# Hybrid transformer block: attention, state-space and pooling mixing, then gated feed-forward

A Trainium2 kernel in raw Bass, and a series of changes to it. Each change is traced through the code, then its result is given.

One block of engine programs runs on the sync, tensor, scalar, vector and GpSimd queues, and explicit semaphores order them against one another. Each loaded matmul operand that needs precision is split into a high part on ScalarE (`hi`) and a remainder on VectorE or GpSimd (`lo`), and `three` adds the three large products in PSUM. An attention loop of `NSTEP` steps comes first, then a barrier (`meet`), then the list `TASKS`, which shares four PSUM bank pairs through `d_full` and `d_free`. The branch results land in `mh` and `ml`, `out_rows` projects them, and VectorE and ScalarE normalise the rows that TensorE turns back. Gate and feed-forward column tiles follow, and a second normalisation ends the kernel.

## The inputs

The reference program's inputs, by name, type and shape:

~~~text
x: float32 [1, 1024, 1024]
p: float32 [1, 1, 1024, 256]
w_in: float32 [1, 1024, 2694]
pool_w: float32 [1, 4, 64, 64]
pool_scale: float32 [1, 256]
ssd_conv_w: float32 [1, 4, 896]
ssd_conv_b: float32 [1, 896]
ssd_dt_bias: float32 [1, 6]
ssd_a_log: float32 [1, 6]
ssd_d: float32 [1, 6]
ssd_norm_w: float32 [1, 384]
w_out: float32 [1, 1024, 1024]
ln1_g: float32 [1, 1024]
ln1_b: float32 [1, 1024]
ffn_w_up: float32 [1, 1024, 5632]
ffn_conv_w: float32 [1, 3, 5632]
ffn_conv_b: float32 [1, 5632]
ffn_w_down: float32 [1, 2816, 1024]
ln2_g: float32 [1, 1024]
ln2_b: float32 [1, 1024]
ple_w_gate: float32 [1, 1024, 1024]
ple_w_proj: float32 [1, 256, 1024]
~~~

## The kernel

This version passes the check below. Parts that the changes do not touch are left out, as marked.

~~~python
from contextlib import ExitStack
import numpy as np
import concourse.bass as bass
from concourse import mybir
F32 = mybir.dt.float32
F32R = mybir.dt.float32r
I32 = mybir.dt.int32
SIGN = -2 ** 31
ALU = mybir.AluOpType
ACT = mybir.ActivationFunctionType
P = 128
D = 1024
S = 1024
HALF = 512
KT = D // P
MT = S // P
HEAD = 64
POOL_W = 256
SSD_W = 384
SSD_HEADS = 6
STATE = 128
CONV = 4
FF = 2816
FF_TILES = FF // P
PER_CHUNK = 2
CHUNKS = FF_TILES // PER_CHUNK
FF_CONV = 3
PLE_TILES = 2
ALPHA = 2.0 ** 0.25
LN_EPS = 1e-5
RMS_EPS = 1e-6
SCALE = HEAD ** -0.5
PAIRS = 3
BIG = 3.0e38
NEG = -3.0e4
COL_Z = POOL_W
COL_XBC = COL_Z + SSD_W
COL_DT = COL_XBC + SSD_W + 4 * STATE
COL_Q = COL_DT + SSD_HEADS
COL_K = COL_Q + 384
COL_V = COL_K + 384
H_TILES = ["x0", "x1", "x2", "B0", "B1", "C0", "C1", "z0", "z1", "z2", "p0", "p1"]
WINDOWS = [["v1", "q1", "k1", "x0", "x1", "x2"], ["v2", "q2", "k2", "B0", "B1", "C0"],
           ["dt", "C1", "z0", "z1", "z2", "p0", "p1"]]
IN_TILES = ["v0", "q0", "k0"] + [t for w in WINDOWS for t in w]
IN_COLS = {"q": COL_Q, "k": COL_K, "v": COL_V, "x": COL_XBC, "B": COL_XBC + SSD_W,
           "C": COL_XBC + SSD_W + 2 * STATE, "z": COL_Z, "p": 0}
TURNED = ["v0", "v1", "v2", "dt"]
UNITS = [("in", 0), ("in", 1)] + [("x", i) for i in range(KT)] + [("in", i) for i in range(2, len(IN_TILES))]
OUT_ORDER = [5, 6, 7, 0, 1, 3, 2, 4]
# ... lines 51 to 57 left out
UNIT = {u: n for n, u in enumerate(UNITS)}
RAWS = 2
RINGS = 3
RING_OF = {}
# ... lines 62 to 65 left out
TABLES = ["ident", "ones", "tri_le", "mask_lt", "cap_lt", "cap_le", "neg_ge", "neg_lt",
          "pool_cnt", "rms_0", "rms_1", "rms_2", "from_first", "from_last"]
STEPS = [(g, qh, kb, hd) for g in range(PAIRS) for qh in range(2)
         for kb in range(4 * qh + 3, -1, -1) for hd in range(2)]
NSTEP = len(STEPS)
PER_PAIR = NSTEP // PAIRS
def first_col(n):
    _, qh, kb, _ = STEPS[n]
    return max(0, P * kb - HALF * qh)
def on_diagonal(n):
    _, qh, kb, _ = STEPS[n]
    return kb >= 4 * qh
def ple_item(kind, j):
    return (2 * j if j > 1 else j) + (0 if kind == "gate" else 1 if j > 1 else 2)
def raw_place(n):
    return n if n < UNIT[("x", 0)] else n - KT
# ... lines 82 to 110 left out
PROLOGUE, BY_STEP = projection_plan()
PLACE = {}
for _it in PROLOGUE + [x[0] for s in BY_STEP for x in s]:
    PLACE[(_it[1], _it[2]) if _it[0] != "turn" else ("turn%d" % _it[1], _it[2])] = _it[3]
DONE_AT = [[it for it, part, parts in s if part == parts - 1] for s in BY_STEP]
STARTS = {}
# ... lines 117 to 120 left out
SPLIT_AT = {}
for _r in range(5, len(IN_TILES)):
    SPLIT_AT.setdefault(STARTS[_r - 2] + 1, []).append(_r)
CONV_AT = [26, 31, 36, 50, 54, 58, 63]
DT_AT = 57
SUMS_AT = 2 + next(s for s, d in enumerate(DONE_AT) if any(it[0] == "sums" for it in d))
BY_RING = {r: n for n, r in RING_OF.items()}
QK_ORDER = [(it[1], it[2]) for it in PROLOGUE + [i for d in DONE_AT for i in d]
            if it[0] == "tile" and it[1][0] in "qk"]
TASKS = ["xt0", "xt1", "bt0", "bt1", "xt2", "xt3", "st0", "st1", "st2", "st3", "cb0", "cb1", "cu0", "cu1",
         "cu2", "cu3", "yy0", "cu4", "cu5", "yy1", "po0", "po1", "yy2", "rm0", "sp0", "sp2"]
TAIL = TASKS.index("rm0")
def task_place(name):
    pairs = [t % 4 if t < TAIL else 2 + (t - TAIL) % 2 for t in range(len(TASKS))]
    t = TASKS.index(name)
    return pairs[t], pairs[:t].count(pairs[t])
DTN = MT * SSD_HEADS
PARAM_SIZES = {"conv_w": 28, "conv_b": 7, "pool_scale": 2, "pool_inv": 2, "ssd_d": 3, "norm_w": 3, "dt_bias": DTN,
               "a_log": DTN, "ln1_g": KT, "ln1_b": KT, "ff_w": 3 * 2 * FF_TILES, "ff_b": 2 * FF_TILES}
PARAMS, N_PARAMS = {}, 0
# ... lines 141 to 143 left out
def build(nc, ctx, a, out):
    kb = 1024
    top = [2 * kb]
    def put(name, shape, dt=F32, at=None):
        size = -(-4 * int(np.prod(shape[1:])) // 32) * 32
        if at is None:
            at = top[0]
            top[0] += size
        assert at + size <= 229368, (name, at, size)
        return nc.alloc_sbuf_tensor_at(name, shape, dt, offset=at)
    def sem(name):
        return ctx.enter_context(nc.semaphore(name))
# ... lines 156 to 175 left out
    def over(name, shape, first, dt=F32, of=0):
        assert first + (4 * int(np.prod(shape[1:])) + of * kb) / (4 * kb) <= 28, name
        return put(name, shape, dt, slot0 + (4 * first + of) * kb)
# ... lines 179 to 222 left out
    ps = ctx.enter_context(nc.psum_tensor("ps", [P, 8, HALF], F32))
    def two(i):
        return ps[:, 2 * i:2 * i + 2, :].rearrange("p b n -> p (b n)")
    def table(name):
        return tab[:, TABLES.index(name), :]
    def param(name, i=0, n=1):
        c = PARAMS[name] + i
        return par[:, c:c + n]
# ... lines 231 to 252 left out
    arg_done, wexp_done, wt_done = sem("arg_done"), sem("wexp_done"), sem("wt_done")
    xdt_done = sem("xdt_done")
    xw_done = sem("xw_done")
    hg_done, sq_done, nrm_done = sem("hg_done"), sem("sq_done"), sem("nrm_done")
    var_done, sqrt_done = sem("var_done"), sem("sqrt_done")
    rms_done = sem("rms_done")
    mixh = sem("mix_hi_done")
    ssd_split = sem("ssd_split")
    sb_split = sem("sb_split")
    pool_sum = sem("pool_sum")
    pool_scaled = sem("pool_scaled")
    pooled = sem("pooled")
    x_in, y_full, y_read, v_eps, v_sqrt = sem("x_in"), sem("y_full"), sem("y_read"), sem("v_eps"), sem("v_sqrt")
    y_norm, t_full, x1_done, x1_split = sem("y_norm"), sem("t_full"), sem("x1_done"), sem("x1_split")
    u_full, u_free, sig_done = sem("u_full"), sem("u_free"), sem("sig_done")
    tap_ff, tap_mid, silu_ff, prod_mid, h_done = (
        sem("tap_ff"), sem("tap_mid"), sem("silu_ff"), sem("prod_mid"), sem("h_done"))
    dn_full, dn_added = sem("dn_full"), sem("dn_added")
    ln_in, o_full, o_eps, o_sqrt, o_aff, o_nrm, o_gain, o_bias = (
        sem("ln_in"), sem("o_full"), sem("o_eps"), sem("o_sqrt"), sem("o_aff"), sem("o_nrm"), sem("o_gain"),
        sem("o_bias"))
    stored = [sem("stored%d" % i) for i in range(4)]
    def meet(eng, k):
        eng.drain().then_inc(barrier, 1)
        eng.wait_ge(barrier, 4 * k)
    def wait_evacuated(eng, p):
        eng.wait_ge(p_free[p % 2], p // 2 + 1)
    def bank_of(p):
        return ps[:, p if p < 4 else p % 2, :]
    def unit_place(n, lo):
        kind, i = UNITS[n]
        if kind == "x":
            return (xl if lo else xh)[:, i, :]
        if kind == "out":
            return (ol if lo else oh)[i][:, :]
        if kind == "p":
            return (pl if lo else ph)[:, i, :]
        if kind == "proj":
            return (pwl if lo else pwh)[:, i, :]
        return (wl if lo else wh)[:, RING_OF[n] % RINGS, :]
    def wait_ring_free(eng, n, it=0):
        if n not in RING_OF or RING_OF[n] < RINGS:
            return
        kind, i = UNITS[BY_RING[RING_OF[n] - RINGS]]
        if kind == "in":
            eng.wait_ge(p_full, PLACE[(IN_TILES[i], 1)] + 1)
        elif kind == "gate":
            eng.wait_ge(u_full, ple_item("gate", i) + 1)
        elif kind == "up":
            eng.wait_ge(u_full, 2 * KT + i + 1 + 4 * it)
        else:
            eng.wait_ge(dn_full, 16 * (i // 2 + 1) + 16 * it)
    def unit_raw(n):
        return stage[:, UNITS[n][1], :] if UNITS[n][0] == "x" else raw[:, n % RAWS, :]
    def hi(n, it=0):
        if UNITS[n][0] == "x":
            nc.scalar.wait_ge(x_raw[UNITS[n][1]], 16)
        else:
            nc.scalar.wait_ge(raw_in[n % RAWS], 16 * (raw_place(n) // RAWS + 1) + 16 * 6 // RAWS * it)
        wait_ring_free(nc.scalar, n, it)
        nc.scalar.activation(unit_place(n, False), unit_raw(n), ACT.Copy).then_inc(hi_done, 1)
    def lo(n, it=0, eng=nc.vector):
        eng.wait_ge(hi_done, n + 1 + 6 * it)
        eng.tensor_tensor(unit_place(n, True), unit_raw(n), unit_place(n, False).bitcast(F32),
                                ALU.subtract).then_inc(split_done, 1)
    def per_head(row, c):
        return sm[:, row, c * SSD_HEADS:(c + 1) * SSD_HEADS].unsqueeze(2).broadcast_to([P, SSD_HEADS, HEAD])
    def heads(ap):
        return ap.rearrange("p (h d) -> p h d", h=SSD_HEADS)
    block = ctx.enter_context(nc.Block())
    @block.sync
    def _(eng):
        def unit_source(n):
            kind, i = UNITS[n]
            return a["u_" + kind][i]
        def load(n):
            if raw_place(n) >= RAWS:
                eng.wait_ge(split_done, n - RAWS + 1 if raw_place(n) >= 2 * RAWS else n - KT - RAWS + 1)
            eng.dma_start(raw[:, n % RAWS, :], unit_source(n)).then_inc(raw_in[n % RAWS], 16)
        def load_x(i):
            eng.dma_start(stage[:, i, :], unit_source(UNIT[("x", i)])).then_inc(x_raw[i], 16)
# ... lines 334 to 372 left out
    def _(eng):
        mm = nc.tensor.matmul
        def three(dst, w_hi, w_lo, x_hi, x_lo, first, last):
            mm(dst, w_hi, x_hi, start=first, stop=False)
            mm(dst, w_hi, x_lo, start=False, stop=False)
            return mm(dst, w_lo, x_hi, start=False, stop=last)
# ... lines 379 to 421 left out
        def suffix(n):
            hd, c0 = STEPS[n][3], first_col(n)
            first = STEPS[n][2] == 4 * STEPS[n][1] + 3
            eng.wait_ge(lo_done, n + 1)
            dst = ps[:, 4 + hd, c0:]
            mm(dst, neg_ge[:, :], sph[:, n % 3, c0:], start=first, stop=False, skip_group_check=True)
            mm(dst, neg_ge[:, :], spl[:, n % 3, c0:], start=False, stop=True,
               skip_group_check=True).then_inc(tri_full, 1)
# ... lines 430 to 473 left out
        def bank_pair(name):
            pair, before = task_place(name)
            if before and name[:2] == "sp":
                eng.wait_ge(var_done, 1)
            elif before:
                eng.wait_ge(d_free[pair], before)
            return two(pair)
        def turn(dst, src):
            return nc.tensor.transpose(dst, src, table("ident"))
        def evacuated(name):
            pair, before = task_place(name)
            eng.wait_ge(d_free[pair], before + 1)
        def out_rows(m, kts):
            if kts[0] == OUT_ORDER[0] and m < 2:
                pairs = [task_place(name) for name in TASKS]
                eng.wait_ge(d_free[m], max(b + 1 for q, b in pairs if q == m))
                eng.wait_ge(sb_split, 3)
            t = slice(m * P, (m + 1) * P)
            for kt in kts:
                eng.wait_ge(split_done, UNIT[("out", kt)] + 1)
                if kt < 2:
                    evacuated("po%d" % kt)
                elif kt < 5:
                    eng.wait_ge(ssd_split, (3, 2, 4).index(kt) + 1)
                for h in range(2):
                    c = slice(h * HALF, (h + 1) * HALF)
                    last = three(two(m % 2)[:, c], mh[:, kt, t], ml[:, kt, t], oh[kt][:, c], ol[kt][:, c],
                                 kt == OUT_ORDER[0], kt == OUT_ORDER[-1])
            return last
        for name in TASKS:
# ... lines 504 to 512 left out
            elif kind == "st":
                eng.wait_ge(xw_done, 2 * (i + 1))
                evacuated("bt1")
            elif kind == "yy":
                eng.wait_ge(wt_done, 2 * (i + 1))
                evacuated("st3")
            elif kind == "po":
                eng.wait_ge(pooled, 2)
            elif kind == "rm":
                eng.wait_ge(sq_done, 2)
            elif kind == "sp":
                if i == 0:
                    out_rows(1, (5, 6, 7))
                    for kt in (0, 1):
                        for m in range(2):
                            out_rows(m, (kt,))
            dst = bank_pair(name)
            if kind == "cu":
                for c in range(MT):
# ... lines 532 to 556 left out
                        r = slice(HEAD * hd, HEAD * hd + HEAD)
                        f = slice((2 * i + hd) * HEAD, (2 * i + hd + 1) * HEAD)
                        mm(dst[r, t], xdt[:, c, f], wt[i % 2][:, hd, t], start=True, stop=False)
                        last = mm(dst[r, t], hs[:, c, f], ce[i % 2][:, hd, t], start=False, stop=True)
            elif kind == "po":
                for h in range(2):
                    s_ = slice(h * HALF, (h + 1) * HALF)
                    last = mm(dst[:, s_], pool_w[:, i, :], ht[:, 10 + i, s_], start=True, stop=True)
            elif kind == "rm":
                for j in range(3):
                    if j == 2:
                        out_rows(0, (5, 6, 7))
                        eng.wait_ge(sq_done, 3)
                    for h in range(2):
                        s_ = slice(h * HALF, (h + 1) * HALF)
                        last = mm(dst[:, s_], table("rms_%d" % j), cv[:, 3 + j, s_], start=j == 0, stop=j == 2)
            elif kind == "sp":
                for h in range(2):
                    s_ = slice(h * HALF, (h + 1) * HALF)
                    if i == 0:
                        eng.wait_ge(rms_done, h + 1)
                    last = mm(dst[:, s_], table("from_last" if i else "from_first"), tmp[:, s_],
                              start=True, stop=True)
            last.then_inc(d_full, 1)
        for kt in OUT_ORDER[5:]:
            for m in range(2):
                last = out_rows(m, (kt,))
                if kt == OUT_ORDER[-1]:
                    last.then_inc(y_full, 1)
        def back(m):
            eng.wait_ge(y_norm, m + 1)
            if m >= 2:
                eng.wait_ge(x1_done, m - 1)
            dst = two(2 + m % 2)
            for kt in range(KT):
                last = turn(dst[:, kt * P:(kt + 1) * P], yn[:, m % 2, kt * P:(kt + 1) * P])
            last.then_inc(t_full, 1)
        for m in range(2, MT):
            eng.wait_ge(y_read, m - 1)
            out_rows(m, OUT_ORDER).then_inc(y_full, 1)
            back(m - 2)
        back(MT - 2)
        def column_tile(item, slot, n, it=0, halves=(0, 1)):
            eng.wait_ge(split_done, n + 1 + 6 * it)
            for h in halves:
                s_ = slice(h * HALF, (h + 1) * HALF)
                for kt in range(KT):
                    c = slice(kt * P, (kt + 1) * P)
                    last = three(two(item % 2)[:, s_], wh[:, slot, c], wl[:, slot, c], mh[:, kt, s_], ml[:, kt, s_],
                                 kt == 0, kt == KT - 1)
            if 1 in halves:
                last.then_inc(u_full, 1)
        def gate_item(j, halves=(0, 1)):
            n = UNIT[("gate", j)]
            column_tile(ple_item("gate", j), RING_OF[n] % RINGS, n, 0, halves)
        def proj_item(j):
            dst = two(ple_item("proj", j) % 2)
            c = slice(j * P, (j + 1) * P)
            for h in range(2):
                s_ = slice(h * HALF, (h + 1) * HALF)
                for i in range(PLE_TILES):
                    last = three(dst[:, s_], pwh[:, i, c], pwl[:, i, c], ph[:, i, s_], pl[:, i, s_],
                                 i == 0, i == PLE_TILES - 1)
            last.then_inc(u_full, 1)
        eng.wait_ge(x1_split, MT // 2)
        gate_item(0, (0,))
        back(MT - 1)
        eng.wait_ge(y_read, MT)
        gate_item(1, (0,))
        eng.wait_ge(x1_split, MT)
        gate_item(0, (1,))
        gate_item(1, (1,))
        eng.wait_ge(split_done, UNIT[("proj", 1)] + 1)
        for j in range(2):
            eng.wait_ge(sig_done, j + 1)
# ... lines 632 to 640 left out
        def up(t, n, it=0):
            if t == 0:
                eng.wait_ge(sig_done, KT)
            else:
                eng.wait_ge(u_free, 2 * KT + t - 1 + 4 * it)
            column_tile(2 * KT + t, RING_OF[n] % RINGS, n, it)
        def turn_back(m):
            if m in (0, MT // 2):
                eng.wait_ge(dn_added, 16 * (CHUNKS - 1) + 8 + 8 * (m // 4))
            if m == 0:
                eng.wait_ge(u_free, 2 * KT + 4 * CHUNKS)
            elif m >= 2:
                eng.wait_ge(o_nrm, m - 1)
            for kt in range(KT):
                last = turn(two(m % 2)[:, kt * P:(kt + 1) * P], acc[:, kt, m * P:(m + 1) * P])
            last.then_inc(o_full, 1)
        def down(n, d, it=0, by_half=False):
            hi_, lo_ = (h2h, h2l) if by_half else (hh, hl)
            def part(k, i, first, last):
                j, h = (k % 8, k // 8) if by_half else (k // 2, k % 2)
                s_, c = slice(h * HALF, (h + 1) * HALF), slice(j * P, (j + 1) * P)
                slot = (RING_OF[n] + i) % RINGS
                return three(ps[:, 4 + k % 4, :], wh[:, slot, c], wl[:, slot, c], hi_[:, i, s_], lo_[:, i, s_],
                             first, last)
            if by_half:
                eng.wait_ge(split_done, n + 1)
                eng.wait_ge(h_done, d // 8 + 2)
                for k in range(4):
# ... lines 669 to 683 left out
        def chunk(c, n, it=0):
            up(4 * c, n, it)
            down(n + 1, 16 * (c - 1), it)
            for t in (1, 2, 3):
                up(4 * c + t, n + 2 + t, it)
# ... lines 689 to 699 left out
    def _(eng):
# ... lines 701 to 738 left out
        for n in range(-2, NSTEP + 1):
# ... lines 740 to 749 left out
            if 0 <= n + 2 < NSTEP:
                k, c0 = n + 2, first_col(n + 2)
                eng.wait_ge(z_full, k + 1)
                if k >= 3:
                    eng.wait_ge(u_done, k - 2)
                act(zs[:, k % 3, c0:], ps[:, 2 + k % 2, c0:], ACT.Copy, scale=SCALE).then_inc(zs_done, 1)
            for it in (DONE_AT[n - 1] if 1 <= n <= NSTEP else []):
                evacuate(it)
            for r in SPLIT_AT.get(n, []):
                hi(UNIT[("in", r)])
            if n in CONV_AT:
# ... lines 761 to 765 left out
                act(cv[:, j, :], ht[:, j, :], ACT.Identity, scale=param("conv_w", 4 * j + 3),
                    bias=param("conv_b", j)).then_inc(tap_done, 1)
            if n == DT_AT + 1:
                eng.wait_ge(dt_v, 1)
                act(sm[:, 2, :], sm[:, 1, :], ACT.Exp).then_inc(dt_a, 1)
                eng.wait_ge(dt_a, 1)
                act(sm[:, 2, :], sm[:, 2, :], ACT.Ln, bias=1.0)
                act(sm[:, 4, :], param("a_log", 0, DTN), ACT.Exp).then_inc(dt_a, 1)
            if n == SUMS_AT:
                eng.wait_ge(decay_done, 1)
                act(sm[:, 8, :], sm[:, 8, :], ACT.Exp).then_inc(dt_a, 1)
                act(sm[:, 9, :], sm[:, 7, :], ACT.Exp).then_inc(dt_a, 1)
            if n >= 1 and STEPS[n - 1][2] == 0 and STEPS[n - 1][3] == 1:
                g, q_half = STEPS[n - 1][:2]
                eng.wait_ge(av_done, n)
                act(sb[:, g, q_half * HALF:(q_half + 1) * HALF], ps[:, 6 + q_half, :],
                    ACT.Copy).then_inc(o_out, 1)
            if n == NSTEP - 1:
                eng.wait_ge(conv_done, 7)
# ... lines 785 to 787 left out
        def task(name):
            eng.wait_ge(d_full, TASKS.index(name) + 1)
            pair = task_place(name)[0]
            return two(pair), d_free[pair]
        for j in (3, 4):
            act(cv[:, j, :], cv[:, j, :], ACT.Silu).then_inc(silu_done, 1)
        for g in range(2):
            src, free = task("bt%d" % g)
            act(bn[:, g, :, :].rearrange("p m n -> p (m n)"), src, ACT.Copy).then_inc(free, 1)
        for j in (5, 6):
            act(cv[:, j, :], cv[:, j, :], ACT.Silu).then_inc(silu_done, 1)
        for j in range(3):
            act(ht[:, 7 + j, :], ht[:, 7 + j, :], ACT.Silu).then_inc(silu_done, 1)
        for g in range(2):
            src, free = task("cb%d" % g)
            act(cb[:, g, :], src, ACT.Copy).then_inc(free, 1)
        def exponents(h):
            eng.wait_ge(arg_done, h + 1)
            if h >= 4:
                eng.wait_ge(d_full, TASKS.index("yy0") + 1)
            elif h >= 2:
                eng.wait_ge(sb_split, 3)
                eng.wait_ge(d_full, TASKS.index("st3") + 1)
            act(wt[h // 2 % 2][:, h % 2, :], tmp[:, :], ACT.Exp).then_inc(wexp_done, 1)
            src, free = task("cu%d" % h)
            act(ce[h // 2 % 2][:, h % 2, :], src, ACT.Exp).then_inc(free, 1)
        def squared(i):
            eng.wait_ge(hg_done, i + 1)
            act(cv[:, 3 + i, :], cv[:, i, :], ACT.Square).then_inc(sq_done, 1)
        nc.scalar.preload_act_table_set("natural_log_exp_and_others")
        def pool_mean(i):
            eng.wait_ge(pool_sum, i + 1)
            for src, rows in ((pa, slice(0, HEAD)), (pb, slice(HEAD, P))):
                inv = par[rows, PARAMS["pool_inv"] + i:PARAMS["pool_inv"] + i + 1]
                last = act(pb[rows, :], src[rows, :], ACT.Copy, scale=inv)
            last.then_inc(pool_scaled, 1)
        pool_mean(0)
        for h in range(SSD_HEADS):
            exponents(h)
            if h == 2:
                pool_mean(1)
        squared(0)
        eng.wait_ge(d_full, TASKS.index("yy1") + 1)
        hi(UNIT[("out", 5)])
        hi(UNIT[("out", 6)])
        for k in range(2):
            src, free = task("po%d" % k)
            act(mh[:, k, :], src, ACT.Copy, scale=param("pool_scale", k)).then_inc(mixh, 1)
        squared(1)
        hi(UNIT[("out", 7)])
        squared(2)
        nc.scalar.preload_act_table(ACT.Sqrt)
        for k in (0, 1):
            hi(UNIT[("out", k)])
        eng.wait_ge(var_done, 1)
        act(tmp[:, :], tmp[:, :], ACT.Sqrt).then_inc(sqrt_done, 1)
        for k, unit in enumerate(OUT_ORDER[5:]):
            hi(UNIT[("out", unit)])
            i = (1, 0, 2)[k]
            eng.wait_ge(nrm_done, k + 1)
            act(mh[:, 2 + i, :], cv[:, i, :], ACT.Copy).then_inc(mixh, 1)
        def gain_bias(m):
            eng.wait_ge(t_full, m + 1)
            for kt in range(KT):
                last = act(acc[:, kt, m * P:(m + 1) * P], two(2 + m % 2)[:, kt * P:(kt + 1) * P], ACT.Identity,
                           scale=param("ln1_g", kt), bias=param("ln1_b", kt))
            last.then_inc(x1_done, 1)
        hi(UNIT[("gate", 0)])
        hi(UNIT[("gate", 1)])
        for m in range(MT):
            eng.wait_ge(v_eps, m + 1)
            act(st[:, m, 15:16], st[:, m, 14:15], ACT.Sqrt).then_inc(v_sqrt, 1)
            if m >= 2:
                gain_bias(m - 2)
        gain_bias(MT - 2)
        for i in range(PLE_TILES):
            hi(UNIT[("p", i)])
        gain_bias(MT - 1)
        for i in range(PLE_TILES):
            hi(UNIT[("proj", i)])
        hi(UNIT[("gate", 2)])
        for j in range(KT):
            item = ple_item("gate", j)
            eng.wait_ge(u_full, item + 1)
# ... lines 872 to 875 left out
        def tap(c, t, it=0):
            item = 2 * KT + 4 * c + t
            eng.wait_ge(u_full, item + 1 + 4 * it)
            if c or t >= 2:
                eng.wait_ge(h_done, 2 * c + t // 2 + 2 * it)
            w, b = PARAMS["ff_w"] + 3 * (4 * c + t) + 2, PARAMS["ff_b"] + 4 * c + t
            act(cf[:, t % 2, :], two(item % 2), ACT.Identity, scale=column(w, 12, it),
                bias=column(b, 4, it)).then_inc(tap_ff, 1)
        def column(c, step, it):
            return par[:, c:c + 1] if isinstance(it, int) else par[:, bass.ds(c + step * it, 1)]
        def gate(c, i, it=0):
            eng.wait_ge(u_free, 2 * KT + 4 * c + 2 * i + 1 + 4 * it)
            act(cf[:, 0, :], cf[:, 0, :], ACT.Silu).then_inc(silu_ff, 1)
# ... lines 889 to 927 left out
        for m in range(MT):
            eng.wait_ge(o_eps, m + 1)
            act(st[:, m, 15:16], st[:, m, 14:15], ACT.Sqrt).then_inc(o_sqrt, 1)
            eng.wait_ge(o_aff, m + 1)
            if m >= 4:
# ... lines 933 to 936 left out
    def _(eng):
        v = nc.vector
        chained = [0]
        def link(ins):
            chained[0] += 1
            ins.then_inc(dve_chain, 1)
            eng.wait_ge(dve_chain, chained[0])
# ... lines 944 to 973 left out
        for n in range(-2, NSTEP + 1):
            if 0 <= n < NSTEP:
# ... lines 976 to 980 left out
                if on_diagonal(n):
                    link(ins)
                    d = u[:, n % 2, c0:c0 + P]
                    ins = v.tensor_tensor(d, d, table("cap_lt"), ALU.min)
                ins.then_inc(u_done, 1)
            if 0 <= n + 1 < NSTEP:
                k, c0 = n + 1, first_col(n + 1)
# ... lines 988 to 998 left out
                v.tensor_tensor(spl[:, k % 3, c0:], sp[:, c0:], sph[:, k % 3, c0:].bitcast(F32),
                                ALU.subtract).then_inc(lo_done, 1)
            if 0 <= n + 2 < NSTEP:
                k, c0 = n + 2, first_col(n + 2)
# ... lines 1003 to 1009 left out
            for j, at in enumerate(CONV_AT):
                b = n - at
                if 1 <= b < CONV:
# ... lines 1013 to 1019 left out
                    else:
                        ins.then_inc(conv_done, 1)
            if n == DT_AT:
                wait_evacuated(eng, PLACE[("turn3", 1)])
                v.tensor_scalar(sm[:, 1, :].bitcast(I32), sm[:, 0, :].bitcast(I32), SIGN, None,
                                ALU.bitwise_or).then_inc(dt_v, 1)
            if n == DT_AT + 2:
# ... lines 1027 to 1029 left out
                v.scalar_tensor_tensor(out=sm[:, 5, :], in0=sm[:, 3, :], scalar=-1.0, in1=sm[:, 4, :],
                                       op0=ALU.mult, op1=ALU.mult).then_inc(dt_v, 1)
        meet(eng, 1)
        def task(name):
            eng.wait_ge(d_full, TASKS.index(name) + 1)
            pair = task_place(name)[0]
            return two(pair), d_free[pair]
        def evacuated(name):
            pair, before = task_place(name)
            eng.wait_ge(d_free[pair], before + 1)
        eng.wait_ge(dt_a, 4)
        for k in range(4):
            src, free = task("xt%d" % k)
            for c in range(2):
                ch = 2 * k + c
                ins = v.tensor_tensor(heads(xdt[:, ch, :]), heads(src[:, c * HALF:c * HALF + SSD_W]),
                                      per_head(3, ch), ALU.mult)
                (ins.then_inc(free, 1) if c else ins.then_inc(xdt_done, 1))
        def argument(h):
            src, _ = task("cu%d" % h)
            if h:
                eng.wait_ge(wexp_done, h)
            for c in range(MT):
                t = slice(c * P, (c + 1) * P)
                ins = v.scalar_tensor_tensor(out=tmp[:, t], in0=src[:, t],
                                             scalar=sm[:, 6, c * SSD_HEADS + h:c * SSD_HEADS + h + 1],
                                             in1=table("cap_le"), op0=ALU.subtract, op1=ALU.min)
            ins.then_inc(arg_done, 1)
        def decayed(h):
            g = h // 3
            w, c_ = wt[h // 2 % 2][:, h % 2, :], ce[h // 2 % 2][:, h % 2, :]
            eng.wait_ge(wexp_done, h + 1)
            v.tensor_tensor(w, w, cb[:, g, :], ALU.mult)
            evacuated("cu%d" % h)
            v.tensor_tensor(c_, c_, cv[:, 5 + g, :], ALU.mult).then_inc(wt_done, 1)
        def gated(i):
            src, free = task("yy%d" % i)
            eng.wait_ge(silu_done, 10)
            v.scalar_tensor_tensor(out=cv[:, i, :], in0=cv[:, i, :], scalar=param("ssd_d", i), in1=src,
                                   op0=ALU.mult, op1=ALU.add).then_inc(free, 1)
            evacuated("yy%d" % i)
            v.tensor_tensor(cv[:, i, :], cv[:, i, :], ht[:, 7 + i, :], ALU.mult).then_inc(hg_done, 1)
        for g in range(PAIRS):
            v.tensor_copy(mh[:, 5 + g, :], sb[:, g, :]).then_inc(mixh, 1)
        for k in range(4):
            src, free = task("st%d" % k)
            for c in range(2 if k < 3 else 1):
                ch = 2 * k + c
                if ch == 0:
                    eng.wait_ge(pool_chain, 1)
                link(v.tensor_tensor(heads(hs[:, ch + 1, :]), heads(hs[:, ch, :]), per_head(9, ch), ALU.mult))
                ins = v.tensor_tensor(hs[:, ch + 1, :], hs[:, ch + 1, :], src[:, c * HALF:c * HALF + SSD_W], ALU.add)
                if c or k == 3:
                    ins.then_inc(free, 1)
                    evacuated("st%d" % k)
                else:
                    link(ins)
        argument(0)
        argument(1)
        decayed(0)
        argument(2)
        decayed(1)
        argument(3)
        decayed(2)
        gated(0)
        argument(4)
        decayed(3)
        argument(5)
        decayed(4)
        gated(1)
        decayed(5)
        for k in range(2):
            src, free = task("po%d" % k)
            eng.wait_ge(mixh, 4 + k)
            v.scalar_tensor_tensor(out=ml[:, k, :], in0=src, scalar=param("pool_scale", k),
                                   in1=mh[:, k, :].bitcast(F32), op0=ALU.mult, op1=ALU.subtract).then_inc(free, 1)
        gated(2)
        eng.wait_ge(split_done, UNIT[("out", 7)])
        lo(UNIT[("out", 7)])
        def normalised(k):
            i = (1, 0, 2)[k]
            src = task("sp%d" % i)[0] if k else tmp[:, :]
            v.scalar_tensor_tensor(out=cv[:, i, :], in0=cv[:, i, :], scalar=param("norm_w", i), in1=src,
                                   op0=ALU.mult, op1=ALU.mult).then_inc(nrm_done, 1)
        def mix_lo(k):
            i = (1, 0, 2)[k]
            eng.wait_ge(mixh, 6 + k)
            v.tensor_tensor(ml[:, 2 + i, :], cv[:, i, :], mh[:, 2 + i, :].bitcast(F32),
                            ALU.subtract).then_inc(ssd_split, 1)
        lo(UNIT[("out", 0)])
        src, free = task("rm0")
        v.tensor_scalar(tmp[:, :], src, 1.0 / (SSD_W // 2), RMS_EPS, ALU.mult, ALU.add).then_inc(var_done, 1)
        lo(UNIT[("out", 1)])
        eng.wait_ge(sqrt_done, 1)
        for h in range(2):
            s_ = slice(h * HALF, (h + 1) * HALF)
            v.reciprocal(tmp[:, s_], tmp[:, s_]).then_inc(rms_done, 1)
        eng.wait_ge(rms_done, 2)
        normalised(0)
        lo(UNIT[("out", OUT_ORDER[5])])
        mix_lo(0)
        normalised(1)
# ... lines 1132 to 1137 left out
        lo(UNIT[("gate", 1)])
        def statistics(m, rows):
            v.bn_stats(st[:, m, 0:6], rows[:, 0:HALF])
            link(v.bn_stats(st[:, m, 6:12], rows[:, HALF:D]))
            link(v.bn_aggr(st[:, m, 12:14], st[:, m, 0:12]))
            return v.tensor_scalar(st[:, m, 14:15], st[:, m, 13:14], LN_EPS, None, ALU.add)
        def split_x1(m):
            eng.wait_ge(x1_done, m + 1)
            t = slice(m * P, (m + 1) * P)
            link(v.tensor_copy(mh[:, :, t], acc[:, :, t]))
            v.tensor_tensor(ml[:, :, t], acc[:, :, t], mh[:, :, t].bitcast(F32), ALU.subtract).then_inc(x1_split, 1)
        for m in range(MT):
            eng.wait_ge(y_full, m + 1)
            eng.wait_ge(x_in, 16 * (m + 1))
            if m >= 2:
                eng.wait_ge(t_full, m - 1)
            v.scalar_tensor_tensor(out=yn[:, m % 2, :], in0=xn[:, :], scalar=ALPHA, in1=two(m % 2),
                                   op0=ALU.mult, op1=ALU.add).then_inc(y_read, 1)
            eng.wait_ge(y_read, m + 1)
            statistics(m, yn[:, m % 2, :]).then_inc(v_eps, 1)
            if 2 <= m < MT - 1:
                split_x1(m - 2)
            eng.wait_ge(v_sqrt, m + 1)
            link(v.reciprocal(st[:, m, 15:16], st[:, m, 15:16]))
            v.tensor_scalar(yn[:, m % 2, :], yn[:, m % 2, :], st[:, m, 12:13], st[:, m, 15:16], ALU.subtract,
                            ALU.mult).then_inc(y_norm, 1)
        split_x1(MT - 3)
        split_x1(MT - 2)
        for i in range(PLE_TILES):
            lo(UNIT[("p", i)])
        split_x1(MT - 1)
        for i in range(PLE_TILES):
            lo(UNIT[("proj", i)])
        lo(UNIT[("gate", 2)])
        for j in range(KT):
            item = ple_item("proj", j)
            eng.wait_ge(sig_done, j + 1)
            eng.wait_ge(u_full, item + 1)
            v.tensor_tensor(sig[:, j % 2, :], sig[:, j % 2, :], two(item % 2), ALU.mult).then_inc(u_free, 1)
            eng.wait_ge(u_free, 2 * j + 1)
            v.scalar_tensor_tensor(out=acc[:, j, :], in0=acc[:, j, :], scalar=ALPHA, in1=sig[:, j % 2, :],
                                   op0=ALU.mult, op1=ALU.add).then_inc(u_free, 1)
            lo(UNIT[("gate", j + 3)] if j + 3 < KT else FFN0 + j + 3 - KT)
        def column(c, step, it):
            return par[:, c:c + 1] if isinstance(it, int) else par[:, bass.ds(c + step * it, 1)]
        def conv(c, t, it=0):
            item = 2 * KT + 4 * c + t
            src = two(item % 2)
            w = PARAMS["ff_w"] + 3 * (4 * c + t)
            eng.wait_ge(tap_ff, 4 * c + t + 1 + 4 * it)
            v.scalar_tensor_tensor(out=cf[:, t % 2, 1:], in0=src[:, :S - 1], scalar=column(w + 1, 12, it),
                                   in1=cf[:, t % 2, 1:], op0=ALU.mult, op1=ALU.add).then_inc(tap_mid, 1)
            eng.wait_ge(tap_mid, 4 * c + t + 1 + 4 * it)
            v.scalar_tensor_tensor(out=cf[:, t % 2, 2:], in0=src[:, :S - 2], scalar=column(w, 12, it),
                                   in1=cf[:, t % 2, 2:], op0=ALU.mult, op1=ALU.add).then_inc(u_free, 1)
        def product(c, i, it=0):
            eng.wait_ge(silu_ff, 2 * c + i + 1 + 2 * it)
            eng.wait_ge(u_free, 2 * KT + 4 * c + 2 * i + 2 + 4 * it)
            v.tensor_tensor(hf[:, :], cf[:, 0, :], cf[:, 1, :], ALU.mult).then_inc(prod_mid, 1)
            eng.wait_ge(prod_mid, 2 * (2 * c + i) + 1 + 4 * it)
            last = c == CHUNKS - 1
            hi_, lo_ = (h2h, h2l) if last else (hh, hl)
            if c and not last:
                eng.wait_ge(dn_full, 16 * c + 16 * it)
            v.tensor_copy(hi_[:, i, :], hf[:, :]).then_inc(prod_mid, 1)
            eng.wait_ge(prod_mid, 2 * (2 * c + i) + 2 + 4 * it)
            v.tensor_tensor(lo_[:, i, :], hf[:, :], hi_[:, i, :].bitcast(F32), ALU.subtract).then_inc(h_done, 1)
        def add_down(c, it=0, by_half=False, ks=range(16)):
            for k in ks:
                eng.wait_ge(dn_full, 16 * c + k + 1 + 16 * it)
                j, h = (k % 8, k // 8) if by_half else (k // 2, k % 2)
                dst = acc[:, j, h * HALF:(h + 1) * HALF]
                if k == 0:
                    eng.wait_ge(u_free, 2 * KT)
                    if c:
                        eng.wait_ge(dn_added, 16 * c + 16 * it)
                v.tensor_tensor(dst, dst, ps[:, 4 + k % 4, :], ALU.add).then_inc(dn_added, 1)
        lo(FFN0 + 3)
        conv(0, 0)
# ... lines 1217 to 1260 left out
        def gain(m):
            eng.wait_ge(o_nrm, m + 1)
            v.tensor_tensor(on[:, m % 4, :], on[:, m % 4, :], lng[:, :], ALU.mult).then_inc(o_gain, 1)
        for m in range(MT):
            eng.wait_ge(o_full, m + 1)
# ... lines 1266 to 1272 left out
            v.scalar_tensor_tensor(out=st[:, m, 12:13], in0=st[:, m, 12:13], scalar=-1.0, in1=st[:, m, 13:14],
                                   op0=ALU.mult, op1=ALU.mult).then_inc(o_aff, 1)
        gain(MT - 1)
    @block.gpsimd
    def _(eng):
        g = nc.gpsimd
        chained = [0]
        def link(ins):
            chained[0] += 1
            ins.then_inc(pool_chain, 1)
            eng.wait_ge(pool_chain, chained[0])
        def doubled(dst, src, k, rows, done=None):
            link(g.tensor_copy(dst[rows, :k], src[rows, :k]))
            ins = g.tensor_tensor(dst[rows, k:], src[rows, k:], src[rows, :S - k], ALU.add)
            if done is None:
                link(ins)
            else:
                ins.then_inc(done, 1)
        meet(eng, 1)
        g.memset(hs[:, 0, :], 0.0).then_inc(pool_chain, 1)
        chained[0] += 1
        eng.wait_ge(dt_a, 4)
        for ch in range(MT):
            if ch % 2:
                pair, before = task_place("xt%d" % (ch // 2))
                eng.wait_ge(d_free[pair], before + 1)
            else:
                eng.wait_ge(xdt_done, ch // 2 + 1)
            g.tensor_tensor(heads(xw[:, ch, :]), heads(xdt[:, ch, :]), per_head(8, ch),
                            ALU.mult).then_inc(xw_done, 1)
        every, upper = slice(0, P), slice(HEAD, P)
        def mean_and_rest(i):
            eng.wait_ge(pool_scaled, i + 1)
            link(g.tensor_tensor(pb[:, 0:16], pb[:, 0:16], table("pool_cnt")[:, 16 * i:16 * i + 16], ALU.mult))
            g.tensor_tensor(ht[:, 10 + i, :], pb[:, :], ht[:, 10 + i, :], ALU.subtract).then_inc(pooled, 1)
            eng.wait_ge(pooled, i + 1)
        doubled(pa, ht[:, 10, :], 1, every)
        doubled(pb, pa, 2, upper, pool_sum)
        eng.wait_ge(pool_sum, 1)
        for k in range(PAIRS):
            eng.wait_ge(mixh, k + 1)
            g.tensor_tensor(ml[:, 5 + k, :], sb[:, k, :], mh[:, 5 + k, :].bitcast(F32),
                            ALU.subtract).then_inc(sb_split, 1)
        mean_and_rest(0)
        doubled(pa, ht[:, 11, :], 1, every)
        doubled(pb, pa, 2, every)
        doubled(pa, pb, 4, every)
        doubled(pb, pa, 8, upper, pool_sum)
        mean_and_rest(1)
        for k in OUT_ORDER[:2]:
            lo(UNIT[("out", k)], eng=g)
        eng.wait_ge(ln_in, 32)
        for m in range(MT):
            eng.wait_ge(o_gain, m + 1)
            g.tensor_tensor(on[:, m % 4, :], on[:, m % 4, :], lnb[:, :], ALU.add).then_inc(o_bias, 1)
def _tiles(w):
    n = w.shape[1] // P
    return w.reshape(KT, P, n, P).transpose(2, 1, 0, 3).reshape(n, P, D)
def _tables():
# ... lines 1332 to 1344 left out
def _columns(v):
    return v.reshape(-1, P).T
def kernel(**inputs):
# ... lines 1348 to 1364 left out
    lanes = lambda v, n: np.broadcast_to(np.tile(v, n), (P, n * len(v)))
# ... lines 1366 to 1383 left out
    aps = {k: nc.dram_tensor(k, v.shape, mybir.dt.from_np(v.dtype), kind="ExternalInput").ap()
           for k, v in arrays.items()}
    out = nc.dram_tensor("out", (S, D), F32, kind="ExternalOutput").ap()
# ... lines 1387 to 1391 left out
~~~

## The check

Each version is built for the chip and then run in the instruction-level simulator with its race detector on. The run must end, and the outputs must be finite and agree with the reference within bounds. A version can fail by a data race (a PSUM bank conflict among them), a semaphore race, a deadlock, NaN or inf, wrong values, a read of memory that it has not written, or a refusal by the build. The simulator fills memory that was never written with NaN and refuses most reads of bytes that still belong to an earlier tile.

## Change 1, to the kernel above

~~~diff
--- before.py
+++ after.py
@@ -259,8 +259,6 @@
     mixh = sem("mix_hi_done")
     ssd_split = sem("ssd_split")
     sb_split = sem("sb_split")
-    pool_sum = sem("pool_sum")
-    pool_scaled = sem("pool_scaled")
     pooled = sem("pooled")
     x_in, y_full, y_read, v_eps, v_sqrt = sem("x_in"), sem("y_full"), sem("y_read"), sem("v_eps"), sem("v_sqrt")
     y_norm, t_full, x1_done, x1_split = sem("y_norm"), sem("t_full"), sem("x1_done"), sem("x1_split")
@@ -815,17 +813,8 @@
             eng.wait_ge(hg_done, i + 1)
             act(cv[:, 3 + i, :], cv[:, i, :], ACT.Square).then_inc(sq_done, 1)
         nc.scalar.preload_act_table_set("natural_log_exp_and_others")
-        def pool_mean(i):
-            eng.wait_ge(pool_sum, i + 1)
-            for src, rows in ((pa, slice(0, HEAD)), (pb, slice(HEAD, P))):
-                inv = par[rows, PARAMS["pool_inv"] + i:PARAMS["pool_inv"] + i + 1]
-                last = act(pb[rows, :], src[rows, :], ACT.Copy, scale=inv)
-            last.then_inc(pool_scaled, 1)
-        pool_mean(0)
         for h in range(SSD_HEADS):
             exponents(h)
-            if h == 2:
-                pool_mean(1)
         squared(0)
         eng.wait_ge(d_full, TASKS.index("yy1") + 1)
         hi(UNIT[("out", 5)])
@@ -1069,8 +1058,6 @@
                                    op0=ALU.mult, op1=ALU.add).then_inc(free, 1)
             evacuated("yy%d" % i)
             v.tensor_tensor(cv[:, i, :], cv[:, i, :], ht[:, 7 + i, :], ALU.mult).then_inc(hg_done, 1)
-        for g in range(PAIRS):
-            v.tensor_copy(mh[:, 5 + g, :], sb[:, g, :]).then_inc(mixh, 1)
         for k in range(4):
             src, free = task("st%d" % k)
             for c in range(2 if k < 3 else 1):
@@ -1085,6 +1072,8 @@
                 else:
                     link(ins)
         argument(0)
+        for g in range(PAIRS):
+            v.tensor_copy(mh[:, 5 + g, :], sb[:, g, :]).then_inc(mixh, 1)
         argument(1)
         decayed(0)
         argument(2)
@@ -1300,25 +1289,25 @@
                 eng.wait_ge(xdt_done, ch // 2 + 1)
             g.tensor_tensor(heads(xw[:, ch, :]), heads(xdt[:, ch, :]), per_head(8, ch),
                             ALU.mult).then_inc(xw_done, 1)
-        every, upper = slice(0, P), slice(HEAD, P)
-        def mean_and_rest(i):
-            eng.wait_ge(pool_scaled, i + 1)
-            link(g.tensor_tensor(pb[:, 0:16], pb[:, 0:16], table("pool_cnt")[:, 16 * i:16 * i + 16], ALU.mult))
-            g.tensor_tensor(ht[:, 10 + i, :], pb[:, :], ht[:, 10 + i, :], ALU.subtract).then_inc(pooled, 1)
-            eng.wait_ge(pooled, i + 1)
-        doubled(pa, ht[:, 10, :], 1, every)
-        doubled(pb, pa, 2, upper, pool_sum)
-        eng.wait_ge(pool_sum, 1)
         for k in range(PAIRS):
             eng.wait_ge(mixh, k + 1)
             g.tensor_tensor(ml[:, 5 + k, :], sb[:, k, :], mh[:, 5 + k, :].bitcast(F32),
                             ALU.subtract).then_inc(sb_split, 1)
-        mean_and_rest(0)
-        doubled(pa, ht[:, 11, :], 1, every)
-        doubled(pb, pa, 2, every)
-        doubled(pa, pb, 4, every)
-        doubled(pb, pa, 8, upper, pool_sum)
-        mean_and_rest(1)
+        every, upper, lower = slice(0, P), slice(HEAD, P), slice(0, HEAD)
+        for i in range(2):
+            x_ = ht[:, 10 + i, :]
+            doubled(pa, ht[:, 10 + i, :], 1, every)
+            s_, d_, k = pa, pb, 2
+            if i == 1:
+                doubled(pb, pa, 2, every)
+                doubled(pa, pb, 4, every)
+                k = 8
+            g.tensor_copy(pb[lower, :], pa[lower, :])
+            doubled(pb, pa, k, upper)
+            link(g.tensor_tensor(pb[:, 0:16], pb[:, 0:16], table("pool_cnt")[:, 16 * i:16 * i + 16], ALU.mult))
+            link(g.tensor_scalar(pb[:, :], pb[:, :], param("pool_inv", i), None, ALU.mult))
+            g.tensor_tensor(x_, pb[:, :], x_, ALU.subtract).then_inc(pooled, 1)
+            eng.wait_ge(pooled, i + 1)
         for k in OUT_ORDER[:2]:
             lo(UNIT[("out", k)], eng=g)
         eng.wait_ge(ln_in, 32)
~~~

The pool scaling moves from ScalarE to GpSimd behind the `sb_split` subtractions, dropping `pool_sum` and `pool_scaled`, and the `mh` copies of `sb` move behind `argument(0)`. Two things are to be checked: whether the copy into `pb[lower, :]` lands before the multiplies read `pb`, and whether `mixh` and `sb_split` reach 3 without depending on work that `exponents(2)` holds back.

On GpSimd `g.tensor_copy(pb[lower, :], pa[lower, :])` carries no semaphore. Behind it `doubled(pb, pa, k, upper)` issues a copy and an add, each under `link`. The Trainium skill's GPSIMD Engine Reference says that an instruction completes only when all eight cores are done, and that each core takes its shares in order. The `link` on the upper copy therefore also covers the lower copy. Both multiplies come behind it and read a finished `pb`, and the subtraction follows their own links.

On VectorE the three copies of `sb` follow `argument(0)`, which waits for `cu0` and no `wexp_done`. `cu0` takes bank pair 0 once `d_free[0]` is 3, from `xt0`, `xt2` and `st2`, all evacuated earlier on VectorE. The `st` tasks need `xw_done`, which GpSimd raises ahead of its `mixh` waits.

GpSimd then takes `mixh` 1 to 3 and raises `sb_split` to 3. ScalarE adds to `mixh` only behind `exponents(5)`, so those three counts are the copies. `exponents(2)` gets its `sb_split` 3 from work that never waits for it.

Verdict: it passes the check.

Result: the version passed the check.

## Change 2, to the kernel above

~~~diff
--- before.py
+++ after.py
@@ -519,7 +519,8 @@
             elif kind == "po":
                 eng.wait_ge(pooled, 2)
             elif kind == "rm":
-                eng.wait_ge(sq_done, 2)
+                out_rows(0, (5, 6, 7))
+                eng.wait_ge(sq_done, 3)
             elif kind == "sp":
                 if i == 0:
                     out_rows(1, (5, 6, 7))
@@ -563,12 +564,9 @@
                     s_ = slice(h * HALF, (h + 1) * HALF)
                     last = mm(dst[:, s_], pool_w[:, i, :], ht[:, 10 + i, s_], start=True, stop=True)
             elif kind == "rm":
-                for j in range(3):
-                    if j == 2:
-                        out_rows(0, (5, 6, 7))
-                        eng.wait_ge(sq_done, 3)
-                    for h in range(2):
-                        s_ = slice(h * HALF, (h + 1) * HALF)
+                for h in range(2):
+                    s_ = slice(h * HALF, (h + 1) * HALF)
+                    for j in range(3):
                         last = mm(dst[:, s_], table("rms_%d" % j), cv[:, 3 + j, s_], start=j == 0, stop=j == 2)
             elif kind == "sp":
                 for h in range(2):
~~~

The `rm` task now runs `out_rows(0, (5, 6, 7))` and waits for `sq_done` 3 before its first matmul, and loops over halves outside the three tables. Two things are to be checked: whether each half of `dst` forms one accumulation group from `start` to `stop`, and whether every wait inside `out_rows(0, (5, 6, 7))` can be met before any `rm0` matmul is issued.

`rm0` is `TASKS[23]`, so `task_place` gives it pair 2, banks 4 and 5. `dst` is 1024 fp32 wide and each `s_` of 512 fills one 2 KiB bank. For each `h` the inner loop runs `j` = 0, 1, 2 with `start=j == 0` and `stop=j == 2`: one clear, two additions, in that bank alone. `out_rows(0, (5, 6, 7))` opens its groups in pair 0, banks 0 and 1, which no `rm` matmul clears.

That call waits for `d_free[0]` 6, from `xt0`, `xt2`, `st2`, `cu0`, `yy0` and `po0`, and for `sb_split` 3. All six tasks were issued ahead of `rm0`. Its `split_done` counts come from `lo` of units 5 and 6 on GpSimd and 7 on VectorE, behind `hi` on ScalarE. VectorE reaches `lo(UNIT[("out", 7)])` before `task("rm0")`.

`sq_done` 3 follows `hg_done` 3 from `gated(2)`, which needs `yy2`, `TASKS[22]`. VectorE and ScalarE issue this work ahead of their waits for `rm0` and `var_done`, and GpSimd waits for neither, so none of these producers waits on `rm0`. Every wait can be met.

Verdict: it passes the check.

Result: the version passed the check.

## Change 3, to the kernel above

~~~diff
--- before.py
+++ after.py
@@ -1037,6 +1037,9 @@
         def evacuated(name):
             pair, before = task_place(name)
             eng.wait_ge(d_free[pair], before + 1)
+        v.memset(hs[:, 0, :], 0.0)
+        for g in range(PAIRS):
+            v.tensor_copy(mh[:, 5 + g, :], sb[:, g, :]).then_inc(mixh, 1)
         eng.wait_ge(dt_a, 4)
         for k in range(4):
             src, free = task("xt%d" % k)
@@ -1069,8 +1072,6 @@
                                    op0=ALU.mult, op1=ALU.add).then_inc(free, 1)
             evacuated("yy%d" % i)
             v.tensor_tensor(cv[:, i, :], cv[:, i, :], ht[:, 7 + i, :], ALU.mult).then_inc(hg_done, 1)
-        for g in range(PAIRS):
-            v.tensor_copy(mh[:, 5 + g, :], sb[:, g, :]).then_inc(mixh, 1)
         for k in range(4):
             src, free = task("st%d" % k)
             for c in range(2 if k < 3 else 1):
~~~

VectorE gains a memset of `hs[:, 0, :]` right after the barrier, and its copies of `sb` into `mh` move there from behind the `xt` products. Two things are to be checked: whether `sb` is complete and `mh[:, 5 + g, :]` free at the new place, and whether all writes of `hs[:, 0, :]`, GpSimd's memset included, are ordered against each other and before its reader.

ScalarE fills `sb` in its step loop, and VectorE copies it into `mh[:, 5 + g, :]`. Both the old and the new place of the copies stand behind VectorE's `meet(eng, 1)`, which waits for `barrier` 4. The `xt` products that they overtake read PSUM and `sm` and write `xdt`; they name neither `sb` nor `mh`. This place does not decide.

`hs[:, 0, :]` now has two writers. `v.memset(hs[:, 0, :], 0.0)` is issued on VectorE right behind the barrier and increments nothing. `g.memset(hs[:, 0, :], 0.0).then_inc(pool_chain, 1)` is issued on GpSimd right behind its own `meet(eng, 1)`. Both are released by the same `barrier` count of 4, and neither engine waits for the other between that point and its memset.

VectorE's `eng.wait_ge(pool_chain, 1)` at `ch == 0` orders GpSimd's memset before the reader, but not the two memsets against each other. They write the same 128 by 384 elements with no order between them, which is a write-write race. Both store 0.0, so a chip would hold zeros in either order; the detector's rule alone is broken.

Verdict: it fails with a data race.

Result: the version failed with a data race.

~~~text
RaceCondition: Single-core race (core 0)
WRITE(states_89) without proper synchronization with prior op WRITE(states_89) which is DVE instruction #527, but this WRITE is only synchronized with DVE instructions through #526.
Prior Instruction I-7836 : DVE Memset wait:S[barrier]>=4 out=[dt.float32@states_89_set:[[3072, 128], [1, 384]]] mode=Const constant=0 
Current Instruction I-8777 :  PL Memset wait:S[barrier]>=4 out=[dt.float32@states_89_set:[[3072, 128], [1, 384]]] mode=Const constant=0  update:S[pool_chain]++1
~~~
